# Strassen up-projection: two of the weight sums formed by accumulating DMAs when a group is loaded

A Trainium2 kernel in Tile, reviewed for correctness before it was run.

## The reference

~~~python
import jax, jax.numpy as jnp
from jax import lax
import numpy as np
D_MODEL = 1024
BATCH = 1
SEQ = 512
DEPTH = 2
HEAD_DIM = 64
FOX_HEADS = 8
NSA_HEADS = 8
NSA_KV_HEADS = 2
NSA_GROUP = NSA_HEADS // NSA_KV_HEADS
CMP_BLOCK = 32
CMP_STRIDE = 16
CMP_HIDDEN = 4 * HEAD_DIM
SEL_BLOCK = 64
SEL_TOPK = 16
WINDOW = 512
Q_BLOCK = 128
ROPE_THETA = 500000.0
ROPE_DIM = HEAD_DIM // 4
D_FF = 4 * D_MODEL
RMS_EPS = 1e-6
FORGET_BIAS_INIT = 3.0
FORCE_SCORE = 1e6
NEG_BIG = -1e30
FOX_W = FOX_HEADS * HEAD_DIM
NSA_W = NSA_HEADS * HEAD_DIM
KV_W = NSA_KV_HEADS * HEAD_DIM
SPLITS = (FOX_W, FOX_W, FOX_W, FOX_HEADS, NSA_W, 6 * KV_W, 3 * NSA_HEADS, D_MODEL, D_MODEL)
D_IN = sum(SPLITS)
kernel_name = 'hybrid_fox_nsa_block'
def rmsnorm(x, g):
    xf = x.astype(jnp.float32)
    y = xf * lax.rsqrt(jnp.mean(xf * xf, axis=-1, keepdims=True) + RMS_EPS)
    return (y * g.astype(jnp.float32)).astype(x.dtype)
def partial_rope(t, pos):
    half = ROPE_DIM // 2
    inv = ROPE_THETA ** (-jnp.arange(half, dtype=jnp.float32) / half)
    ang = pos.astype(jnp.float32)[:, None] * inv[None, :]
    cos, sin = jnp.cos(ang), jnp.sin(ang)
    x1 = t[..., :half].astype(jnp.float32)
    x2 = t[..., half:ROPE_DIM].astype(jnp.float32)
    rot = jnp.concatenate([x1 * cos - x2 * sin, x2 * cos + x1 * sin], axis=-1)
    return jnp.concatenate([rot.astype(t.dtype), t[..., ROPE_DIM:]], axis=-1)
def to_heads(t, n):
    B, T, _ = t.shape
    return t.reshape(B, T, n, HEAD_DIM).transpose(0, 2, 1, 3)
def from_heads(o):
    B, H, T, dh = o.shape
    return o.transpose(0, 2, 1, 3).reshape(B, T, H * dh)
def n_cmp_blocks(T):
    return (T - CMP_BLOCK) // CMP_STRIDE + 1
def cmp_end_positions(T):
    return jnp.arange(n_cmp_blocks(T)) * CMP_STRIDE + CMP_BLOCK - 1
def cmp_to_sel_matrix(T):
    nc, n_sel = n_cmp_blocks(T), T // SEL_BLOCK
    cs = np.arange(nc) * CMP_STRIDE
    ce = cs + CMP_BLOCK
    ss = np.arange(n_sel) * SEL_BLOCK
    se = ss + SEL_BLOCK
    ov = np.clip(np.minimum(ce[:, None], se[None, :]) - np.maximum(cs[:, None], ss[None, :]), 0, None)
    return (ov / CMP_BLOCK).astype(np.float32)
def fox_attention(q, k, v, log_f):
    B, H, T, dh = q.shape
    c = jnp.cumsum(log_f, axis=-1)
    nb = T // Q_BLOCK
    qb = q.reshape(B, H, nb, Q_BLOCK, dh).transpose(2, 0, 1, 3, 4)
    cb = c.reshape(B, H, nb, Q_BLOCK).transpose(2, 0, 1, 3)
    kpos = jnp.arange(T)
    scale = HEAD_DIM ** -0.5
    def block(args):
        i, qi, ci = args
        qpos = i * Q_BLOCK + jnp.arange(Q_BLOCK)
        s = jnp.einsum('bhqd,bhkd->bhqk', qi, k, preferred_element_type=jnp.float32) * scale
        s = s + ci[..., :, None] - c[..., None, :]
        s = jnp.where(kpos[None, :] <= qpos[:, None], s, -jnp.inf)
        p = jax.nn.softmax(s, axis=-1)
        return jnp.einsum('bhqk,bhkd->bhqd', p.astype(v.dtype), v)
    out = lax.map(block, (jnp.arange(nb), qb, cb))
    return out.transpose(1, 2, 0, 3, 4).reshape(B, H, T, dh)
def compress_blocks(t, pos_emb, w1, b1, w2, b2):
    B, G, T, dh = t.shape
    nc = n_cmp_blocks(T)
    idx = np.arange(nc)[:, None] * CMP_STRIDE + np.arange(CMP_BLOCK)[None, :]
    blocks = t[:, :, idx, :] + pos_emb
    flat = blocks.reshape(B, G, nc, CMP_BLOCK * dh)
    return jax.nn.gelu(flat @ w1 + b1) @ w2 + b2
def nsa_attention(q, kc, vc, ks, vs, kw, vw):
    B, G, R, T, dh = q.shape
    n_sel = T // SEL_BLOCK
    top = min(SEL_TOPK, n_sel)
    nb = T // Q_BLOCK
    scale = HEAD_DIM ** -0.5
    cmp_end = cmp_end_positions(T)
    sel_map = jnp.asarray(cmp_to_sel_matrix(T))
    ks_blocks = ks.reshape(B, G, n_sel, SEL_BLOCK, dh)
    vs_blocks = vs.reshape(B, G, n_sel, SEL_BLOCK, dh)
    pad = ((0, 0), (0, 0), (WINDOW, 0), (0, 0))
    kw_pad = jnp.pad(kw, pad)
    vw_pad = jnp.pad(vw, pad)
    gather = jax.vmap(jax.vmap(lambda blocks, ix: blocks[ix]))
    qb = q.reshape(B, G, R, nb, Q_BLOCK, dh).transpose(3, 0, 1, 2, 4, 5)
    sel_ids = jnp.arange(n_sel)
    blk_start = sel_ids * SEL_BLOCK
    def block(args):
        i, qi = args
        q0 = i * Q_BLOCK
        qpos = q0 + jnp.arange(Q_BLOCK)
        s = jnp.einsum('bgrqd,bgnd->bgrqn', qi, kc, preferred_element_type=jnp.float32) * scale
        valid_c = cmp_end[None, :] <= qpos[:, None]
        p_c = jax.nn.softmax(jnp.where(valid_c, s, NEG_BIG), axis=-1) * valid_c
        o_c = jnp.einsum('bgrqn,bgnd->bgrqd', p_c.astype(vc.dtype), vc)
        imp = jnp.einsum('bgrqn,ns->bgqs', p_c, sel_map)
        future = blk_start[None, :] > qpos[:, None]
        forced = (sel_ids[None, :] == (qpos // SEL_BLOCK)[:, None]) | (sel_ids[None, :] == 0)
        imp = jnp.where(future, -1.0, jnp.where(forced, FORCE_SCORE, imp))
        _, idx = lax.top_k(imp, top)
        kg = gather(ks_blocks, idx).reshape(B, G, Q_BLOCK, top * SEL_BLOCK, dh)
        vg = gather(vs_blocks, idx).reshape(B, G, Q_BLOCK, top * SEL_BLOCK, dh)
        kpos = (idx[..., None] * SEL_BLOCK + jnp.arange(SEL_BLOCK)).reshape(B, G, Q_BLOCK, top * SEL_BLOCK)
        valid_s = kpos <= qpos[None, None, :, None]
        s = jnp.einsum('bgrqd,bgqkd->bgrqk', qi, kg, preferred_element_type=jnp.float32) * scale
        p_s = jax.nn.softmax(jnp.where(valid_s[:, :, None], s, -jnp.inf), axis=-1)
        o_s = jnp.einsum('bgrqk,bgqkd->bgrqd', p_s.astype(vg.dtype), vg)
        kwin = lax.dynamic_slice_in_dim(kw_pad, q0, WINDOW + Q_BLOCK, axis=2)
        vwin = lax.dynamic_slice_in_dim(vw_pad, q0, WINDOW + Q_BLOCK, axis=2)
        kpos_w = q0 - WINDOW + jnp.arange(WINDOW + Q_BLOCK)
        diff = qpos[:, None] - kpos_w[None, :]
        valid_w = (kpos_w[None, :] >= 0) & (diff >= 0) & (diff < WINDOW)
        s = jnp.einsum('bgrqd,bgkd->bgrqk', qi, kwin, preferred_element_type=jnp.float32) * scale
        p_w = jax.nn.softmax(jnp.where(valid_w, s, -jnp.inf), axis=-1)
        o_w = jnp.einsum('bgrqk,bgkd->bgrqd', p_w.astype(vwin.dtype), vwin)
        return o_c, o_s, o_w
    o_c, o_s, o_w = lax.map(block, (jnp.arange(nb), qb))
    unblock = lambda o: o.transpose(1, 2, 3, 0, 4, 5).reshape(B, G, R, T, dh)
    return unblock(o_c), unblock(o_s), unblock(o_w)
def hybrid_layer(x, norm_mix, w_in, b_forget, cmp_pos, cmp_w1, cmp_b1, cmp_w2, cmp_b2,
                 w_o_fox, w_o_nsa, w_out, norm_mlp, w_up, w_down):
    B, T, _ = x.shape
    h = rmsnorm(x, norm_mix)
    proj = h @ w_in
    q_a, k_a, v_a, f_a, q_b, kv_b, g_b, gate_a, gate_b = jnp.split(
        proj, np.cumsum(SPLITS)[:-1].tolist(), axis=-1)
    log_f = jax.nn.log_sigmoid((f_a + b_forget).astype(jnp.float32)).transpose(0, 2, 1)
    o_a = fox_attention(to_heads(q_a, FOX_HEADS), to_heads(k_a, FOX_HEADS), to_heads(v_a, FOX_HEADS), log_f)
    y_a = from_heads(o_a) @ w_o_fox
    pos = jnp.arange(T)
    q_n = partial_rope(to_heads(q_b, NSA_HEADS), pos).reshape(B, NSA_KV_HEADS, NSA_GROUP, T, HEAD_DIM)
    kc, vc, ks, vs, kw, vw = [to_heads(t, NSA_KV_HEADS) for t in jnp.split(kv_b, 6, axis=-1)]
    kc = compress_blocks(kc, cmp_pos[0], cmp_w1[0], cmp_b1[0], cmp_w2[0], cmp_b2[0])
    kc = partial_rope(kc, cmp_end_positions(T))
    vc = compress_blocks(vc, cmp_pos[1], cmp_w1[1], cmp_b1[1], cmp_w2[1], cmp_b2[1])
    ks = partial_rope(ks, pos)
    kw = partial_rope(kw, pos)
    o_c, o_s, o_w = nsa_attention(q_n, kc, vc, ks, vs, kw, vw)
    g = jax.nn.sigmoid(g_b).reshape(B, T, NSA_HEADS, 3).transpose(0, 2, 1, 3)
    g = g.reshape(B, NSA_KV_HEADS, NSA_GROUP, T, 3)
    o_n = g[..., 0:1] * o_c + g[..., 1:2] * o_s + g[..., 2:3] * o_w
    y_b = from_heads(o_n.reshape(B, NSA_HEADS, T, HEAD_DIM)) @ w_o_nsa
    mixed = jax.nn.sigmoid(gate_a) * y_a + jax.nn.sigmoid(gate_b) * y_b
    x = x + mixed @ w_out
    h = rmsnorm(x, norm_mlp)
    return x + jnp.square(jax.nn.relu(h @ w_up)) @ w_down
def setup_inputs(seed: int = 0) -> dict:
    key = jax.random.key(seed)
    ks = jax.random.split(key, 17)
    f32 = jnp.float32
    nrm = lambda k, shape, fan_in: jax.random.normal(k, shape, f32) * fan_in ** -0.5
    return {
        'x': jax.random.normal(ks[0], (BATCH, SEQ, D_MODEL), f32),
        'norm_mix': 1.0 + 0.02 * jax.random.normal(ks[1], (DEPTH, D_MODEL), f32),
        'w_in': nrm(ks[2], (DEPTH, D_MODEL, D_IN), D_MODEL),
        'b_forget': FORGET_BIAS_INIT + 0.1 * jax.random.normal(ks[3], (DEPTH, FOX_HEADS), f32),
        'cmp_pos': 0.02 * jax.random.normal(ks[4], (DEPTH, 2, CMP_BLOCK, HEAD_DIM), f32),
        'cmp_w1': nrm(ks[5], (DEPTH, 2, CMP_BLOCK * HEAD_DIM, CMP_HIDDEN), CMP_BLOCK * HEAD_DIM),
        'cmp_b1': 0.02 * jax.random.normal(ks[6], (DEPTH, 2, CMP_HIDDEN), f32),
        'cmp_w2': nrm(ks[7], (DEPTH, 2, CMP_HIDDEN, HEAD_DIM), CMP_HIDDEN),
        'cmp_b2': 0.02 * jax.random.normal(ks[8], (DEPTH, 2, HEAD_DIM), f32),
        'w_o_fox': nrm(ks[9], (DEPTH, FOX_W, D_MODEL), FOX_W),
        'w_o_nsa': nrm(ks[10], (DEPTH, NSA_W, D_MODEL), NSA_W),
        'w_out': nrm(ks[11], (DEPTH, D_MODEL, D_MODEL), D_MODEL),
        'norm_mlp': 1.0 + 0.02 * jax.random.normal(ks[12], (DEPTH, D_MODEL), f32),
        'w_up': nrm(ks[13], (DEPTH, D_MODEL, D_FF), D_MODEL),
        'w_down': 0.5 * nrm(ks[14], (DEPTH, D_FF, D_MODEL), D_FF),
        'norm_final': 1.0 + 0.02 * jax.random.normal(ks[15], (D_MODEL,), f32),
    }
def reference(x, norm_mix, w_in, b_forget, cmp_pos, cmp_w1, cmp_b1, cmp_w2, cmp_b2,
              w_o_fox, w_o_nsa, w_out, norm_mlp, w_up, w_down, norm_final):
    for l in range(DEPTH):
        x = hybrid_layer(x, norm_mix[l], w_in[l], b_forget[l], cmp_pos[l], cmp_w1[l], cmp_b1[l],
                         cmp_w2[l], cmp_b2[l], w_o_fox[l], w_o_nsa[l], w_out[l],
                         norm_mlp[l], w_up[l], w_down[l])
    return rmsnorm(x, norm_final)
_drawn_inputs = setup_inputs
def setup_inputs(seed=0):
    import zlib
    import numpy as np
    out = dict(_drawn_inputs(seed))
    spreads = {}
    factors = {'norm_mix': 6.233,
     'b_forget': 3.511,
     'cmp_pos': 8.0,
     'cmp_b1': 8.0,
     'cmp_b2': 7.141,
     'norm_mlp': 3.565,
     'norm_final': 2.855}
    for name, (base, spread) in spreads.items():
        noise = np.random.default_rng([zlib.crc32(name.encode()), seed]).standard_normal(out[name].shape)
        drawn = base * np.exp(spread * noise) if base else spread * noise
        out[name] = __import__('jax').numpy.asarray(drawn.astype(out[name].dtype))
    for name, factor in factors.items():
        out[name] = (out[name] * factor).astype(out[name].dtype)
    return out
~~~

## The kernel before

This version passed the check below.

Parts that the change does not touch are left out, as marked.

~~~python
from collections import deque
from contextlib import ExitStack
import numpy as np
import concourse.bacc as bacc
import concourse.bass as bass
import concourse.tile as tile
from concourse import mybir
from concourse.bass_utils import run_bass_kernel_spmd
F32 = mybir.dt.float32
F32R = mybir.dt.float32r
AF = mybir.ActivationFunctionType
OP = mybir.AluOpType
AX = mybir.AxisListType
L = 2
D = 1024
T = 512
KT = D // 128
NB = T // 128
HD = 64
NEG = -1e30
BIG = 3.0e38
SWAP = [8, 9, 10, 11, 12, 13, 14, 15, 0, 1, 2, 3, 4, 5, 6, 7] + list(range(16, 32))
C_QA, C_KA, C_VA, C_F, C_QB = 0, 512, 1024, 1536, 1544
C_KC, C_VC, C_KS, C_VS, C_KW, C_VW = (2056 + 128 * i for i in range(6))
C_G, C_GA, C_GB = 2824, 2848, 3872
COLS = dict(b1=4, b2k=1, pos_k=16, pos_v=16, w2k=256, w2v=128, bf=8, b2v=64)
OFF, N_SMALL = {}, 0
# ... lines 28 to 30 left out
CONST = dict(ident=128, tri=128, mask=512, cmask=128, rowv=4, ccmp=64, scmp=64)
COFF, N_CONST = {}, 0
# ... lines 33 to 66 left out
def layout(a):
    d = {}
    d["xT"] = np.ascontiguousarray(a["x"].reshape(T, D).T.reshape(KT, 128, T))
    wb, wva, wg2, wo, wout, wup, wdn, wd2, w1, small = ([] for _ in range(10))
    for l in range(L):
        w = a["w_in"][l]
# ... lines 73 to 88 left out
        wout.append(col_blocks(a["w_out"][l]))
        wup.append(col_blocks(a["w_up"][l]))
        wdn.append(col_blocks(a["w_down"][l][3072:]))
        b = a["w_down"][l][:3072].reshape(6, 4, 128, 4, 2, 128)
# ... lines 93 to 96 left out
        s["b2k"] = np.tile(a["cmp_b2"][l, 0], 2)[:, None]
# ... lines 98 to 106 left out
    d["wb"], d["wva"], d["wg2"], d["wo"] = st(wb), st(wva), st(wg2), st(wo)
    d["wout"], d["wup"], d["wdn"], d["wd2"], d["w1"], d["small"] = (
        st(v) for v in (wout, wup, wdn, wd2, w1, small))
    c = constants()
    d["const"] = np.ascontiguousarray(np.concatenate([c[n] for n in CONST], axis=1), dtype=np.float32)
# ... lines 112 to 120 left out
class Body:
    def __init__(self, ctx, tc, nc, a):
        self.tc, self.nc, self.a = tc, nc, a
        P = lambda name, bufs, **kw: ctx.enter_context(tc.tile_pool(name=name, bufs=bufs, **kw))
# ... lines 125 to 128 left out
    BUFS = dict(raw=2, wh=2, wl=2, uh=8, ul=8, oh=8, ol=8, va=4, kd=2, q2=3, vn=1, e=2, t2=12, tmp=3,
                hl=1, r=1, crs=1, small=1, cc=1, s4=6, big=1, kcz=1, g4=2)
    def t(self, tag, shape, dt=F32, name=None):
        return self.sb.tile(shape, dt, name=name or tag, tag=tag, bufs=self.BUFS[tag])
    def p(self, tag):
        return self.ps.tile([128, 512], F32, name="ps_" + tag, tag=tag, bufs=2)
    def fetch(self):
        if self.plan:
            src, n, *tag = self.plan.popleft()
            tag = tag[0] if tag else self.raws.popleft() if self.raws else "raw"
            raw = self.t(tag, [128, 1024], name="raw")
            self.nc.sync.dma_start(raw[:, :n], src)
            self.loaded.append((raw, src, n))
    def convert(self):
        nc = self.nc
        if not self.loaded:
            self.fetch()
        if not self.loaded:
            return
        raw, src, n = self.loaded.popleft()
        if self.spots:
            h, lo = self.spots.popleft()
        else:
            h = self.t("wh", [128, 1024], F32R)
            lo = self.t("wl", [128, 1024], F32R)
        nc.scalar.copy(h[:, :n], raw[:, :n])
        nc.vector.tensor_tensor(lo[:, :n], raw[:, :n], h[:, :n].bitcast(F32), op=OP.subtract)
        self.split.append((h, lo, src, n))
        self.fetch()
# ... lines 158 to 181 left out
    LEAD = 1
# ... lines 183 to 194 left out
    def sumsq(self, x, acc, last=False):
# ... lines 196 to 207 left out
        o = self.t("tmp", [128, T], name="acc")[:, :n]
        (nc.vector if last else nc.gpsimd).tensor_tensor(o, s, acc[0], op=OP.add)
        return [o]
    def table(self, f, after):
        self.nc.scalar.activation(self.t("s4", [128, 1], name="warm"), after[:, :1], f)
    def rstd(self, acc, tags=("O", "O"), wait=iter(()), exp=True, copy=True):
        nc = self.nc
        n = acc[0].shape[-1] // 128
        ps = self.p(tags[0])
        for b in range(n):
            for i, t in enumerate(acc):
                nc.tensor.matmul(ps[:, 2 * b:2 * b + 2], t[:, b * 128:(b + 1) * 128],
                                 self.ones2, start=i == 0, stop=i == len(acc) - 1)
        v, s, y, z = (self.t("s4", [128, NB], name=k)[:, :n] for k in "vsyz")
        nc.vector.tensor_scalar(v, ps[:, 0:2 * n:2], 1.0 / D, 1e-6, op0=OP.mult, op1=OP.add)
        nc.scalar.activation(s, v, AF.Sqrt)
        if exp:
# ... lines 225 to 228 left out
        rc = self.t("g4", [128, NB], name="rcol")[:, :n]
        nc.vector.scalar_tensor_tensor(rc, z, 1.5, y, op0=OP.add, op1=OP.mult)
        for _ in range(2):
            next(wait, None)
# ... lines 233 to 239 left out
        if not copy:
            R = self.t("r", [128, T], name="R")[:, :128 * n]
            nc.scalar.copy(R, ps)
            return rows(tags[2]), R
        R = self.t("r", [128, T], name="R")[:, :128 * n]
# ... lines 245 to 278 left out
    def roped(self, ps):
# ... lines 280 to 284 left out
        nc.vector.tensor_tensor(sh, sh, self.CRS[:, 1], op=OP.mult)
        nc.vector.tensor_tensor(o, o, sh, op=OP.add)
        return o
    def scaled(self, ps):
# ... lines 289 to 297 left out
    def k_pair(self, x, fox=None):
        hl = self.hilo(x, 1.0)
        kd = self.t("kd", [128, 2, 2, T], F32R)
        for e in range(2):
            for f in range(2):
                self.nc.sync.dma_start(kd[f * 64:(f + 1) * 64, e].bitcast(F32),
                                         hl[e * 64:(e + 1) * 64].bitcast(F32))
            if fox is not None:
                h = 2 * fox + e
                self.nc.sync.dma_start(kd[64:66, e, 1].bitcast(F32), self.CC[h:h + 33:32].bitcast(F32))
        return kd
    def q_pair(self, x, fox=False):
        hl = self.hilo(x, 0.125)
        q2 = self.t("q2", [128, 2, T], F32R)
        for e in range(2):
            for f in range(2):
                self.nc.sync.dma_start(q2[f * 64:(f + 1) * 64, e].bitcast(F32),
                                         hl[e * 64:(e + 1) * 64, f].bitcast(F32))
        if not fox:
            return q2
        qx = []
        for e in range(2):
            t = self.t(("oh", "ol")[e], [128, T], F32R, name="qx")
            self.nc.gpsimd.memset(t[64:128].bitcast(F32), 0.0)
            self.nc.gpsimd.memset(t[64:66].bitcast(F32), 1.0)
            self.nc.sync.dma_start(t[:64].bitcast(F32), hl[e * 64:(e + 1) * 64, 0].bitcast(F32))
            qx.append(t)
        return q2, qx
    def scores(self, u):
        nc = self.nc
        q, k = u["q"](), u["k"]()
        E = self.t("e", [128, 1280], name="E")
        sm = self.t("s4", [128, NB], name="sm")
        u["E"] = []
        for i in range(NB):
# ... lines 333 to 340 left out
            e = E[:, 64 * i * (i + 1):64 * (i + 1) * (i + 2)]
            mx = self.t("s4", [128, 1], name="mx")
            nc.vector.tensor_tensor_reduce(e, ps[:, :n], self.mask[:, T - n:], -1.0, BIG, OP.add, OP.min, mx)
            nc.scalar.activation(e, e, AF.Exp, bias=mx, scale=-1.0, accum_out=sm[:, i:i + 1])
            u["E"].append(e)
            yield
        r = self.t("s4", [128, NB], name="rr")
        nc.vector.reciprocal(r, sm)
        if "gate" in u:
# ... lines 350 to 353 left out
    def transposes(self, u):
        nc = self.nc
        E = u["E"]
        u["pt"] = []
        for g in range(3):
# ... lines 359 to 365 left out
            n = 128 * len(todo)
            h = self.t("t2", [128, T], F32R, name="pth")
            lo = self.t("t2", [128, T], F32R, name="ptl")
            o = 0
            if g == 2:
# ... lines 371 to 377 left out
    def values(self, u):
# ... lines 379 to 381 left out
        O = u["O"][0]
# ... lines 383 to 431 left out
    def compress(self, kc, vc, small, l):
        nc, a = self.nc, self.a
        A = []
        for x, pos in ((kc, "pos_k"), (vc, "pos_v")):
            t = [self.t("t2", [128, 8, 2, 32], name="ca") for _ in range(2)]
            v = x.rearrange("p (n j r) -> p r j n", j=8, r=2)
            for half in range(2):
# ... lines 439 to 449 left out
        def load(c):
            for i in range(2 if c < 8 else 0):
                raw = self.t(("oh", "ol")[i], [128, T], name="w1")
                nc.sync.dma_start(raw, a["w1"][l, i, c].rearrange("p j m -> p (j m)"))
                loaded.append(raw)
        load(0)
        load(1)
# ... lines 457 to 473 left out
        for c in range(2):
            nc.tensor.transpose(pt[:, c * 128:(c + 1) * 128], h[:, c * 128:(c + 1) * 128], self.ident)
        bias = self.t("s4", [128, 4], name="bias")
        nc.vector.tensor_add(bias, pt[:, 31:256:64], small[:, OFF["b1"]:OFF["b1"] + 4])
        g = self.t("tmp", [128, 4, 64], name="g")
# ... lines 479 to 481 left out
        nc.vector.tensor_mul(x3, g, g)
        nc.vector.tensor_scalar(x3, x3, 0.044715, 1.0, op0=OP.mult, op1=OP.add)
        nc.vector.tensor_mul(x3, x3, g)
        nc.scalar.activation(x3, x3, AF.Tanh, scale=float(np.sqrt(2.0 / np.pi)))
        G = self.t("tmp", [128, 4, 64], name="G")
        nc.vector.scalar_tensor_tensor(G, x3, 1.0, g, op0=OP.add, op1=OP.mult)
        G = G.rearrange("p (c i) n -> p c i n", c=2)
        Gv = self.t("tmp", [128, 2, 2, 4, 32], name="Gv")
# ... lines 490 to 515 left out
        for hk in range(2):
            nc.vector.scalar_tensor_tensor(v[:, hk], pv[:, hk * 64:hk * 64 + 64], 0.5, b2v, op0=OP.mult, op1=OP.add)
        for k in range(4):
            s = slice(32 * k, 32 * k + 32)
# ... lines 520 to 522 left out
    def cmp_probs(self, hk, q2):
# ... lines 524 to 545 left out
        z = self.t("s16", [128, 16])
        nc.vector.tensor_reduce(z, x3, AX.X, OP.add)
        nc.vector.reciprocal(z, z)
        gt = self.gates[:, :, 0, 4 * hk:4 * hk + 4]
# ... lines 550 to 556 left out
        for f in range(2):
            c = self.t("t2", [128, T], F32R, name="cp")
            s, o = (slice(64 * e, 64 * e + 64) for e in (f, 1 - f))
            nc.scalar.copy(c[s], pt[s])
# ... lines 561 to 566 left out
    def setup(self):
        nc, a = self.nc, self.a
        self.ct = self.cp.tile([128, N_CONST], F32, name="ct")
        nc.sync.dma_start(self.ct, a["const"])
        self.load_small(0)
        self.ident = self.const("ident")
        self.mask = self.const("mask")
        self.CC = self.cp.tile([40, T], F32R, name="CC")
        nc.vector.memset(self.CC.bitcast(F32), 0.0)
        self.kcz = self.cp.tile([128, 2, 2, 224], F32R, name="kcz")
        nc.gpsimd.memset(self.kcz.bitcast(F32), 0.0)
        self.vz = self.cp.tile([128, 2, 2, 128], F32R, name="vz")
        nc.gpsimd.memset(self.vz.bitcast(F32), 0.0)
    def forget(self, z):
        nc = self.nc
        f = [self.t("s32", [128, 32], name="f") for _ in range(5)]
        e, s, s2, p, m = f
        nc.vector.scalar_tensor_tensor(e, z, -1.0, z, op0=OP.mult, op1=OP.min)
        nc.scalar.activation(e, e, AF.Exp)
        nc.vector.tensor_scalar(s, e, 2.0, None, op0=OP.add)
        nc.vector.reciprocal(s, s)
        nc.vector.tensor_mul(s, s, e)
        nc.vector.tensor_mul(s2, s, s)
        nc.vector.tensor_scalar(p, s2, 1.0 / 15, None, op0=OP.mult)
        for c in (13, 11, 9, 7, 5, 3):
            nc.vector.scalar_tensor_tensor(p, p, 1.0 / c, s2, op0=OP.add, op1=OP.mult)
        nc.vector.scalar_tensor_tensor(p, p, 1.0, s, op0=OP.add, op1=OP.mult)
        nc.vector.tensor_scalar(m, z, 0.0, None, op0=OP.min)
        nc.vector.scalar_tensor_tensor(p, p, 2.0, m, op0=OP.mult, op1=OP.subtract)
# ... lines 596 to 611 left out
    def order(self, l):
# ... lines 613 to 633 left out
        yield from ((flat(a["wout"][l, m]), 1024) for m in range(8))
        yield from ((flat(a["wup"][l, j]), 1024) for j in range(self.PLAIN))
        yield from ((a["wd2"][l, c, m], 1024, *(("crs",) if 4 * c + m > 5 else ())) for c in range(6) for m in range(4))
        yield from ((flat(a["wdn"][l, m]), 1024, *(("crs",) if m == 0 else ())) for m in range(8))
    def layer(self, l, u):
# ... lines 639 to 652 left out
        VF = []
# ... lines 654 to 661 left out
        VN = self.t("vn", [128, NB, 4, 128], F32R)
        z = self.t("z", [128, NB, 8])
        th = self.t("th", [128, NB, 24])
        rch = self.t("s4", [128, NB], name="rch")
        nc.vector.tensor_scalar(rch, rc, 0.5, None, op0=OP.mult)
        for b in range(NB):
            pv = g2[b][:, :256].rearrange("p (h d) -> p h d", h=4)
            r = rc[:, b:b + 1]
            nc.vector.scalar_tensor_tensor(z[:, b], g2[b][:, 256:264], r, small[:, OFF["bf"]:OFF["bf"] + 8],
                                           op0=OP.mult, op1=OP.add)
            nc.scalar.activation(th[:, b], g2[b][:, 264:288], AF.Tanh, scale=rch[:, b:b + 1])
            nc.scalar.activation(VN[:, b, :, :64], pv, AF.Copy, scale=r)
            nc.vector.scalar_tensor_tensor(VN[:, b, :, 64:], pv, r, VN[:, b, :, :64].bitcast(F32),
                                           op0=OP.mult, op1=OP.subtract)
        self.gates = gt = self.t("gates", [128, NB, 3, 8])
        nc.vector.tensor_scalar(gt, th.rearrange("p b (h c) -> p b c h", c=3), 0.5, 0.5, op0=OP.mult, op1=OP.add)
        for b in range(NB):
            nc.vector.tensor_scalar(gt[:, b, 0], gt[:, b, 0], self.const("rowv")[:, b:b + 1], None, op0=OP.mult)
        self.CRS = self.t("crs", [128, 2, T])
        nc.sync.dma_start(self.CRS, a["rope"])
        for i in range(2):
            nc.gpsimd.tensor_tensor(self.CRS[:, i], self.CRS[:, i], R, op=OP.mult)
        self.forget(z.rearrange("p b h -> p (b h)"))
        st = {}
# ... lines 686 to 721 left out
        MA = [self.t("va", [128, 2, T], name="ma") for _ in range(4)]
        ya = [st["oa", p] for p in range(4)]
        def nsa_units(h):
            p, e = divmod(h, 2)
            hk, r = divmod(h, 4)
            O = [None]
# ... lines 728 to 751 left out
        def gated(m0):
# ... lines 753 to 755 left out
            for m in (m0, m0 + 1):
                yield from half(0, m, w)
                nc.vector.scalar_tensor_tensor(MA[m // 2][:, m % 2], st["ga", m], 1.0, st["y"],
                                               op0=OP.add, op1=OP.mult)
        def fill2():
            yield from cmp_gen(0)
# ... lines 762 to 784 left out
        for m in range(8):
# ... lines 786 to 788 left out
            t, y = st["gb", m], MA[m // 2][:, m % 2]
            nc.vector.scalar_tensor_tensor(t, t, 1.0, st["y"], op0=OP.add, op1=OP.mult)
            nc.vector.tensor_add(y, y, t)
            if m % 2:
                mix()
        for m in range(4):
            mix()
        x = [self.t("t2", [128, T], name="x") for _ in range(KT)]
        for k in range(KT):
            nc.scalar.dma_start(x[k], self.x_src[k])
# ... lines 799 to 809 left out
    PLAIN = 8
    def mlp(self, l, x, u, acc, gm):
        nc, a = self.nc, self.a
        R = None
# ... lines 814 to 834 left out
        S = Strassen(self, l, x, gm)
        D = downs()
# ... lines 837 to 839 left out
        for j in range(self.PLAIN):
            ps = self.bank()
            w = self.weights(a["wup"][l, j].rearrange("p k c -> p (k c)"))
            run(self.gemm(ps, w, 0, u))
            if R is None and j == 0:
                pend.append(ps)
                continue
            if R is None:
                R, _ = self.rstd(acc, (self.turn_tag(), self.turn_tag()))
                prep = S.prepare(R)
                for p in pend:
                    act(p)
            act(ps)
            for _ in range(3):
                next(prep, None)
        conv = S.convert(g0)
        for i in range(12):
            next(D)()
            if i < 7:
                next(prep, None)
                next(prep, None)
            elif i == 7:
                run(prep)
            else:
                next(conv, None)
                next(conv, None)
            if i == 10:
                S.load(g0 + 1)
        run(conv)
        for g, n in zip(range(g0, 16), (2, 2, 3, 3, 4, 4, 4, 4, 4, 3, 1, 0)):
            S.load(g + 2)
            S.unit(g, D, n, acts)
        for d in D:
            d()
        u_next = []
        acts = acts[24:]
        if l + 1 < L:
            acc = []
            self.load_small(l + 1)
            for m in range(8):
                ps = self.bank()
                w = self.weights(a["wdn"][l, m].rearrange("p k c -> p (k c)"))
                run(self.gemm(ps, w, 0, acts))
                nc.vector.tensor_add(x[m], x[m], ps)
                acc = self.sumsq(x[m], acc, m == 7)
                u_next.append(self.make_u(x[m], self.gain[:, 16 * l + 16:16 * l + 24], m))
                nc.scalar.dma_start(self.xs[m], x[m])
        else:
            self.last(x, acts, a["wdn"][l])
        self.acc = acc
        return u_next
    def last(self, x, acts, wdn):
        nc, a = self.nc, self.a
        n = T // 2
        spots = []
        for _ in range(2):
            t = self.t("kd", [128, 2, 1024], F32R, name="wkd")
            spots.append((t[:, 0], t[:, 1]))
        for tag in ("va", "va", "q2"):
            spots.append(tuple(self.t(tag, [128, 1024], F32R, name="w" + tag) for _ in range(2)))
        t = self.t("vn", [128, 2, 1024], F32R, name="wvn")
        spots.append((t[:, 0], t[:, 1]))
        spots = deque(spots)
        self.spots = spots
        ws = []
        xs = [[(h[:, s], lo[:, s]) for h, lo in acts] for s in (slice(0, n), slice(n, T))]
        def weigh():
            ws.append(self.weights(wdn[len(ws)].rearrange("p k c -> p (k c)")))
        def products(f, m):
            if f == 0 and m:
                weigh()
            ps = self.bank()[:, :n]
            if f == 0 and m == 0:
                weigh()
                yield from self.gemm(ps, ws[0], 0, xs[f][:7], ks=7, stop=False)
                p1 = self.bank()[:, :n]
                weigh()
                yield from self.gemm(p1, ws[1], 0, xs[f][:7], ks=7, stop=False)
                yield from self.gemm(ps, ws[0], 7, xs[f][7:], ks=1, start=False)
                add(f, 0, ps)
                yield from self.gemm(p1, ws[1], 7, xs[f][7:], ks=1, start=False)
                add(f, 1, p1)
            else:
                yield from self.gemm(ps, ws[m], 0, xs[f])
                add(f, m, ps)
        def add(f, m, ps):
            xm = x[m][:, f * n:(f + 1) * n]
            nc.vector.tensor_add(xm, xm, ps)
            acc[f] = self.sumsq(xm, acc[f], m == 7 and ("sum", "apart")[f])
            nc.scalar.activation(xm, xm, AF.Copy, scale=self.gain[:, 32 + m:33 + m])
        def out(f, wait):
            tags = [self.turn_tag() for _ in range(2 + f)]
            R, r = self.rstd(acc[f], tags, wait=wait, exp=False, copy=f == 0)
            for k, w in ((0, 2), (6, 1), (2, 2), (7, 1), (4, 1), (5, 1)):
                y = self.t("t2", [128, 2, n], name="y")[:, :w]
                for j in range(w):
                    pool = k > 5 or f == 0 and j
                    (nc.gpsimd if pool else nc.vector).tensor_tensor(
                        y[:, j], x[k + j][:, f * n:(f + 1) * n], r if f and pool else R, op=OP.mult)
                (nc.scalar if f and k > 5 else nc.sync).dma_start(a["yT"][f, :, k:k + w], y)
        acc = [[], []]
        run(chain(*[products(0, m) for m in (0, 2, 3, 4, 5, 6, 7)]))
        rest = chain(*[products(1, m) for m in range(8)])
        for _ in range(6):
            next(rest)
        out(0, rest)
        run(rest)
        out(1, iter(()))
    FOX_FILL = 1.8
    NSA_FILL = 0.95
    BUFS.update(zz=4)
    WARM = 10
    def load_small(self, l):
        if l < L:
            self.small = self.t("small", [128, N_SMALL])
            self.nc.sync.dma_start(self.small, self.a["small"][l])
    def first_u(self, u, k):
        x = self.t("t2", [128, T], name="x")
        self.nc.sync.dma_start(x, self.a["xT"][k])
        u.append(self.make_u(x, self.gain[:, :8], k))
        return x
    def go(self):
        nc, a = self.nc, self.a
        self.gain = self.cp.tile([128, 40], F32, name="gain")
        nc.scalar.dma_start(self.gain, a["gain"])
        self.ones2 = self.cp.tile([128, 2], F32, name="ones")
        nc.vector.memset(self.ones2, 1.0)
        ones = self.t("tmp", [128, 128], name="ones")
        nc.vector.memset(ones, 1.0)
        ps = self.p("PT")
        for _ in range(self.WARM):
            nc.tensor.matmul(ps[:, :128], ones, ones, start=True, stop=True)
        warm = self.t("s4", [128, 1], name="warm")
        nc.scalar.activation(warm, ones[:, :1], AF.Exp)
        self.xs = [self.dp.tile([128, T], F32, name=f"xs{k}") for k in range(KT)]
        self.x_src = [a["xT"][k] for k in range(KT)]
        self.acc, u = [], []
        self.plan = deque(x for l in range(L) for x in self.order(l))
        self.loaded, self.split = deque(), deque()
        self.raws = deque(("e", "e"))
        for l in range(L):
            u = self.layer(l, u)
            self.x_src = self.xs
class Strassen:
    def __init__(self, body, l, x, gm):
        self.b, self.nc, self.l, self.x, self.gm = body, body.nc, l, x, gm
        self.raw, self.ops = {}, {}
    def prepare(self, R):
        b, nc = self.b, self.nc
        k12 = [b.t("kd", [128, 2, 2, 2, 256], F32R, name="t12") for _ in range(2)]
        k34 = [b.t("va", [128, 2, 2, 256], F32R, name="t34") for _ in range(4)]
        t = b.t("vn", [128, 2, 2, 2, 256], F32R, name="b1")
        k1 = [t[:, 0], t[:, 1]] + [b.t("q2", [128, 2, 2, 256], F32R, name="b1") for _ in range(2)]
        k22 = [b.t(tag, [128, 2, 2, 256], F32R, name="b22") for tag in ("q2", "hl")]
        t1, t2 = ([k12[p // 2][:, p % 2, i] for p in range(4)] for i in range(2))
        t3, t4 = ([k34[p][:, i] for p in range(4)] for i in range(2))
        n11, b21 = ([k1[p][:, i] for p in range(4)] for i in range(2))
        self.xs = [n11, t1, t2, t4, t3, b21, [k22[p // 2][:, p % 2] for p in range(4)]]
        V, A = nc.vector, nc.scalar
        f = lambda ap: ap.bitcast(F32)
        def rest(o, x, sign=1.0):
            if sign == 1.0:
                V.tensor_tensor(o[..., 1, :], x, f(o[..., 0, :]), op=OP.subtract)
            else:
                V.scalar_tensor_tensor(o[..., 1, :], x, sign, f(o[..., 0, :]), op0=OP.mult, op1=OP.subtract)
        for p in range(4):
            q = []
            for i in (p, p + 4):
                t = b.t("t2", [128, T], name="bs")
                V.scalar_tensor_tensor(t, self.x[i], self.gm[:, i:i + 1], R, op0=OP.mult, op1=OP.mult)
                q.append(t)
                yield
            (b11, b12), (x21, b22) = ((t[:, :256], t[:, 256:]) for t in q)
            t12, t34 = (b.t("t2", [128, 2, 256], name="ts") for _ in range(2))
            V.tensor_tensor(t12[:, 0], b12, b11, op=OP.subtract)
            V.tensor_tensor(t12[:, 1], b22, t12[:, 0], op=OP.subtract)
            yield
            V.tensor_tensor(t34[:, 0], b12, b22, op=OP.subtract)
            V.tensor_tensor(t34[:, 1], x21, t12[:, 1], op=OP.subtract)
            yield
            o12, o34, o22 = k12[p // 2][:, p % 2], k34[p], k22[p // 2][:, p % 2]
            A.copy(o12[:, :, 0], t12)
            A.copy(o34[:, :, 0], t34)
            A.activation(n11[p][:, 0], b11, AF.Copy, scale=-1.0)
            A.copy(b21[p][:, 0], x21)
            A.activation(o22[:, 0], b22, AF.Copy, scale=-1.0)
            rest(o12, t12)
            yield
            rest(o34, t34)
            yield
            rest(n11[p], b11, -1.0)
            rest(b21[p], x21)
            yield
            rest(o22, b22, -1.0)
            yield
    def load(self, g):
        if g < 16:
            b = self.b
            self.raw[g] = []
            for m in (2 * g + 1, 2 * g):
                t = b.t(("e", "raw")[g % 2], [128, 1024], name="raw")
                self.nc.sync.dma_start(t, b.a["wup"][self.l, m].rearrange("p k c -> p (k c)"))
                self.raw[g].append(t)
    def convert(self, g):
        if g == 16:
            return
        b, nc = self.b, self.nc
        r1, r2 = self.raw.pop(g)
        a11, a12, a21, a22 = r1[:, :512], r1[:, 512:], r2[:, :512], r2[:, 512:]
        s1, s2, s3, s4 = (b.t("t2", [128, 512], name="s") for _ in range(4))
        G = nc.gpsimd
        G.tensor_tensor(s1, a21, a22, op=OP.add)
        G.tensor_tensor(s3, a11, a21, op=OP.add)
        ops = self.ops[g] = []
        for i, src in enumerate((a11, s1, s2, a22, s3, a12, s4)):
            if i == 2:
                nc.vector.tensor_tensor(s2, s1, a11, op=OP.add)
                nc.vector.tensor_tensor(s4, s2, a12, op=OP.add)
            h = b.t("uh", [128, 512], F32R, name="sh")
            lo = b.t("ul", [128, 512], F32R, name="sl")
            nc.scalar.copy(h, src)
            nc.vector.tensor_tensor(lo, src, h.bitcast(F32), op=OP.subtract)
            ops.append((h, lo))
            yield
    def product(self, ps, g, i, new):
        h, lo = self.ops[g][i]
        for p in range(4):
            c = slice(p * 128, (p + 1) * 128)
            x = self.xs[i][p]
            mm = lambda o, w, x, **kw: self.nc.tensor.matmul(o, w, x, skip_group_check=True, **kw)
            mm(ps, h[:, c], x.rearrange("p a c -> p (a c)"), start=new and p == 0, stop=False)
            mm(ps[:, :256], lo[:, c], x[:, 0], start=False, stop=p == 3)
    def unit(self, g, D, n, acts):
        b, nc = self.b, self.nc
        V, A = nc.vector, nc.scalar
        conv = self.convert(g + 1)
        places = iter({1: (1,), 2: (0, 1), 3: (1, 2, 3), 4: (0, 1, 2, 3)}.get(n, ()))
        place = [next(places, None)]
        here = iter(range(4))
        def between():
            if next(here) == place[0]:
                place[0] = next(places, None)
                next(D)()
        def product(i, onto=None):
            ps = b.bank() if onto is None else onto
            self.product(ps, g, i, onto is None)
            return ps
        m = product(0)
        y = b.t("zz", [128, 2, 512], name="y")
        A.copy(y[:, 0], m)
        next(conv, None)
        p5 = product(1)
        z = b.t("zz", [128, 2, 512], name="z")
        A.copy(z[:, 1], p5)
        next(conv, None)
        between()
        product(2, m)
        A.activation(y[:, 1], m, AF.Copy, scale=-1.0)
        next(conv, None)
        p4 = product(3)
        A.copy(z[:, 0], p4)
        next(conv, None)
        between()
        product(4, m)
        V.tensor_tensor(z, z, m[:, None, :].to_broadcast([128, 2, 512]), op=OP.add)
        tags = ("uh", "ul") if self.l == L - 1 and g > 13 else ("oh", "ol")
        self.act(self.halves(z), acts, tags)
        next(conv, None)
        p2 = product(5)
        V.tensor_tensor(y[:, 0], p2, y[:, 0], op=OP.subtract)
        next(conv, None)
        between()
        product(6, p5)
        V.tensor_tensor(y[:, 1], y[:, 1], p5, op=OP.subtract)
        self.act(self.halves(y), acts, tags)
        next(conv, None)
        between()
        for _ in conv:
            pass
    def halves(self, y):
        v = y.rearrange("p k (a c) -> p k a c", a=2)
        c = y[:, 0]
        self.nc.vector.tensor_tensor(c.rearrange("p (k c) -> p k c", k=2), v[:, :, 0], v[:, :, 1], op=OP.add)
        return c
    def act(self, c, acts, tags):
        b, nc = self.b, self.nc
        h, lo = (b.t(tag, [128, T], F32R, name=n) for tag, n in zip(tags, ("oh", "ol")))
        nc.scalar.activation(c, c, AF.Relu)
        nc.scalar.activation(c, c, AF.Square)
        nc.scalar.copy(h, c)
        nc.gpsimd.tensor_tensor(lo, c, h.bitcast(F32), op=OP.subtract)
        acts.append((h, lo))
def chain(*gens):
    for g in gens:
        yield from g
def alternate(a, b):
    live = [a, b]
    while live:
        for g in list(live):
            try:
                next(g)
            except StopIteration:
                live.remove(g)
            else:
                yield
def build(arrays):
    nc = bacc.Bacc("TRN2", target_bir_lowering=False, num_devices=1, dynamic_dma_scratch_size=1024)
    a = {k: nc.dram_tensor(k, v.shape, mybir.dt.from_np(v.dtype), kind="ExternalInput").ap()
         for k, v in arrays.items()}
    a["yT"] = nc.dram_tensor("yT", (2, 128, KT, T // 2), F32, kind="ExternalOutput").ap()
    with tile.TileContext(nc) as tc, ExitStack() as ctx:
        Body(ctx, tc, nc, a).go()
    return nc
def kernel(**inputs):
    arrays = layout({k: np.asarray(v) for k, v in inputs.items()})
    nc = build(arrays)
    r = run_bass_kernel_spmd(nc, [arrays], core_ids=[0])
    y = np.asarray(r.results[0]["yT"])
    return np.ascontiguousarray(y.transpose(0, 3, 2, 1)).reshape(1, T, D)
~~~

## The change

In each Strassen group, two of the four weight combinations, a21+a22 and a11+a21, were formed by GpSimd adds in `convert`. They now come from accumulating DMAs issued from the GpSimd queue as part of `load`. The first sum is built in place over the a21 half of `r2`. The second starts as a fresh copy of a21 in its own tile and has a11 added to it, so `convert` needs only two temporaries and GpSimd does less arithmetic.

~~~diff
--- before.py
+++ after.py
@@ -1039,18 +1039,21 @@
             for m in (2 * g + 1, 2 * g):
                 t = b.t(("e", "raw")[g % 2], [128, 1024], name="raw")
                 self.nc.sync.dma_start(t, b.a["wup"][self.l, m].rearrange("p k c -> p (k c)"))
                 self.raw[g].append(t)
+            r1, r2 = self.raw[g]
+            s3 = b.t("t2", [128, 512], name="s")
+            self.nc.sync.dma_start(s3, b.a["wup"][self.l, 2 * g].rearrange("p k c -> p (k c)")[:, :512])
+            self.nc.gpsimd.dma_start(r2[:, :512], r2[:, 512:], accum_op=OP.add)
+            self.nc.gpsimd.dma_start(s3, r1[:, :512], accum_op=OP.add)
+            self.raw[g].append(s3)
     def convert(self, g):
         if g == 16:
             return
         b, nc = self.b, self.nc
-        r1, r2 = self.raw.pop(g)
-        a11, a12, a21, a22 = r1[:, :512], r1[:, 512:], r2[:, :512], r2[:, 512:]
-        s1, s2, s3, s4 = (b.t("t2", [128, 512], name="s") for _ in range(4))
-        G = nc.gpsimd
-        G.tensor_tensor(s1, a21, a22, op=OP.add)
-        G.tensor_tensor(s3, a11, a21, op=OP.add)
+        r1, r2, s3 = self.raw.pop(g)
+        a11, a12, s1, a22 = r1[:, :512], r1[:, 512:], r2[:, :512], r2[:, 512:]
+        s2, s4 = (b.t("t2", [128, 512], name="s") for _ in range(2))
         ops = self.ops[g] = []
         for i, src in enumerate((a11, s1, s2, a22, s3, a12, s4)):
             if i == 2:
                 nc.vector.tensor_tensor(s2, s1, a11, op=OP.add)
~~~

## The check

The check is the build for the chip, then a run in the instruction-level simulator with its race detector on. The run must end, and the outputs must be finite and agree with the reference within bounds. The ways it can end:

A. it passes
B. a data race: two accesses to the same memory (SBUF, PSUM or DRAM) that nothing orders, a PSUM bank conflict among them
C. a semaphore race: a wait that different increments can meet, or an increment or clear that is not ordered with a wait and can change what the wait sees
D. deadlock or hang: instructions wait on each other for ever, whether the build finds the cycle, the simulator stops, or the run times out
E. NaN or inf turns up in an output or on the way
F. wrong values: finite, but they differ from the reference by more than the check allows
G. a read of memory that was never written or still holds another tile's data, or an access out of bounds
H. the build refuses the kernel: no space, an operand or instruction that the hardware rules do not allow, or a check of the builder such as low-precision accumulation
I. the chip stops the program with an error

## The review, before the run

**Algebra.** `r2[:, :512]` holds a21 and receives `r2[:, 512:]`, which is a22, so it becomes s1. `s3` is loaded from the first 512 columns of block `2 * g`, which is a21, and receives `r1[:, :512]`, which is a11. Nothing later needs plain a21. The operand tuple `(a11, s1, s2, a22, s3, a12, s4)` keeps its order and meaning. These are fp32 adds of the same two values, so the numerics are unchanged.

**Legality.** Accumulation during DMA is allowed only from GpSimd, as the Trainium skill's page "DMA: Bandwidth & Descriptors" says, and both accumulates are on `nc.gpsimd`. Source and destination are fp32 `[128, 512]`. The halves of `r2` are disjoint. The kernel reserves only `dynamic_dma_scratch_size=1024`. Each DMA has 128 rows of 2 KiB, about nine write descriptors per engine, so overflow looks unlikely.

**Ordering.** The plain loads into `r1`, `r2` and `s3`, the accumulates, and the reads in `convert` are all accesses to tracked tiles, so they get semaphores. `s3` rereads DRAM, so it does not depend on the overwritten a21. No race or unwritten read appears.

**Raw slots.** The `("e", "raw")[g % 2]` alternation is unchanged. Each tag has two slots, and each group uses two.

**Slots of tag `t2`.** There are 12. `x = [self.t("t2", [128, T], name="x") for _ in range(KT)]` holds eight through the whole MLP, because the down projections still add into `x[m]` at the end. Four remain.

In steady state, `S.load(g + 2)` takes one for s3(g+2), s3(g+1) is still live, and `convert(g+1)` takes s2 and s4. That is exactly four and it fits.

The prologue is the doubtful place. `conv = S.convert(g0)` pops `raw[g0]`, yet the visible calls load only `g0 + 1` and later. `S` is created just before the three hidden lines that precede the plain loop, so `S.load(g0)` must stand there. s3(g0) is therefore first written before any `t2` tile of `prepare`.

`prepare` then needs four `t2` tiles at once for p = 0:
- `q[0]` supplies b11 and b12.
- `q[1]` supplies x21 and b22.
- `t12` is read by `V.tensor_tensor(t34[:, 1], x21, t12[:, 1], op=OP.subtract)`.
- `t34` is first written by `V.tensor_tensor(t34[:, 0], b12, b22, op=OP.subtract)`.

The count is 8 x + 1 s3 + q0 + q1 + t12 = 12, so `t34` is the thirteenth.

No holder can leave first:
- q0 and q1 are inputs of the write that is waiting.
- t12 is needed by the second half of `t34`.
- The x tiles live until the down projections finish.
- s3(g0) is released only after its split at i == 4 in `convert(g0)`.

That split needs the fifth `uh` tile. It follows the third in first-write order, and the third is filled from s2. s2 is itself a `t2` tile first written after every `t2` tile of `prepare`. The circle is t34 → s3 release → fifth `uh` → third `uh` → s2 → after t34.

Reordering across engines cannot break it, since first writes within a tag keep code order. The old code put all four sums in `convert`, after `prepare` had drained, so four free slots sufficed.

**Escape.** A hidden raise of `t2` above 12 would remove the cycle. The listed tags already add up to roughly 219 KiB per partition of 224 KiB, so there is little room for it.

**Least trust:** `s3 = b.t("t2", [128, 512], name="s")` inside `load`, for the first group.

Chances: A 7%, B 1%, C 1%, D 84%, E 0.5%, F 2%, G 1%, H 3%, I 0.5%.

Forecast: D.

## The result

The version deadlocked.

~~~text
DeadlockException: Deadlock detected!
Tile raw_5027 (needed by I-5028, InstDMACopy from kernel.py::140) is waiting for a slot of tag 'crs' of pool 'sb' (bufs=1); all of that tag's slots are held by raw_4973.
Tile raw_5070 (needed by I-5071, InstDMACopy from kernel.py::1041) is waiting for a slot of tag 'e' of pool 'sb' (bufs=2); all of that tag's slots are held by raw_4398, raw_4400.
Tile ts_4523 (needed by I-4564, InstTensorTensor from kernel.py::1017) is waiting for a slot of tag 't2' of pool 'sb' (bufs=12); all of that tag's slots are held by bs_4518, bs_4520, s_4402, ts_4522, x_4062, x_4063, x_4064, x_4065, x_4066, x_4067, x_4068, x_4069.
Tile wh_5023 (needed by I-5025, InstTensorCopy from kernel.py::154) is waiting for a slot of tag 'wh' (without tag= or offset=, a tile's tag is its name) of pool 'sb' (bufs=2); all of that tag's slots are held by wh_4935, wh_4969.
Tile ps_O_4992 (needed by I-4993, InstMatmult from kernel.py::175) is waiting for a slot of tag 'O' of pool 'ps' (bufs=2); all of that tag's slots are held by ps_O_4825, ps_O_4913.
Tile ps_mm_5016 (needed by I-5017, InstMatmult from kernel.py::175) is waiting for a slot of tag 'mm' of pool 'ps' (bufs=2); all of that tag's slots are held by ps_mm_4842, ps_mm_4928.
Tile ps_S_5052 (needed by I-5053, InstMatmult from kernel.py::175) is waiting for a slot of tag 'S' of pool 'ps' (bufs=2); all of that tag's slots are held by ps_S_4868, ps_S_4948.
Tile raw_5227 (needed by I-5228, InstDMACopy from kernel.py::1041) is waiting for a slot of tag 'raw' (without tag= or offset=, a tile's tag is its name) of pool 'sb' (bufs=2); all of that tag's slots are held by raw_5044, raw_5046.
If the tiles on a line above must be live at the same time, raise bufs= for their tag or give some of them another tag.
  line 1158, in kernel: nc = build(arrays)
  line 1153, in build: with tile.TileContext(nc) as tc, ExitStack() as ctx:
~~~

## The repair

A later version passed the same check. Against the failing version:

~~~diff
--- before.py
+++ after.py
@@ -1035,27 +1035,33 @@
     def load(self, g):
         if g < 16:
             b = self.b
             self.raw[g] = []
             for m in (2 * g + 1, 2 * g):
                 t = b.t(("e", "raw")[g % 2], [128, 1024], name="raw")
                 self.nc.sync.dma_start(t, b.a["wup"][self.l, m].rearrange("p k c -> p (k c)"))
                 self.raw[g].append(t)
             r1, r2 = self.raw[g]
-            s3 = b.t("t2", [128, 512], name="s")
-            self.nc.sync.dma_start(s3, b.a["wup"][self.l, 2 * g].rearrange("p k c -> p (k c)")[:, :512])
+            if g > b.PLAIN // 2:
+                self.raw[g].append(self.third(g))
             self.nc.gpsimd.dma_start(r2[:, :512], r2[:, 512:], accum_op=OP.add)
-            self.nc.gpsimd.dma_start(s3, r1[:, :512], accum_op=OP.add)
-            self.raw[g].append(s3)
+    def third(self, g):
+        b = self.b
+        s3 = b.t("t2", [128, 512], name="s")
+        self.nc.sync.dma_start(s3, b.a["wup"][self.l, 2 * g].rearrange("p k c -> p (k c)")[:, :512])
+        self.nc.gpsimd.dma_start(s3, self.raw[g][0][:, :512], accum_op=OP.add)
+        return s3
     def convert(self, g):
         if g == 16:
             return
         b, nc = self.b, self.nc
+        if len(self.raw[g]) == 2:
+            self.raw[g].append(self.third(g))
         r1, r2, s3 = self.raw.pop(g)
         a11, a12, s1, a22 = r1[:, :512], r1[:, 512:], r2[:, :512], r2[:, 512:]
         s2, s4 = (b.t("t2", [128, 512], name="s") for _ in range(2))
         ops = self.ops[g] = []
         for i, src in enumerate((a11, s1, s2, a22, s3, a12, s4)):
             if i == 2:
                 nc.vector.tensor_tensor(s2, s1, a11, op=OP.add)
                 nc.vector.tensor_tensor(s4, s2, a12, op=OP.add)
             h = b.t("uh", [128, 512], F32R, name="sh")
~~~

## Which parts matter

Each of these was run through the same check:

- only the part of the repair at lines 1044 to 1048 (from `s3 = b.t("t2", [128, 512], name="s")`) of the failing version: was refused by the build ("ValueError: not enough values to unpack (expected 3, got 2) /   line 981, in go: u = self.layer(l, u) /   line 809, in layer: return self.mlp(l, x, u, acc, gm)")
- only the part of the repair at lines 1053 to 1053 (from `r1, r2, s3 = self.raw.pop(g)`) of the failing version: deadlocked, as before

## Why

The fault is the tile that `load` now takes from tag `t2`: `s3 = b.t("t2", [128, 512], name="s")`. For the first Strassen group it is written before `prepare` and last read after `prepare`, so it holds a slot across code that needs every free slot.

The first group is g0 = 4. The plan covers `PLAIN = 8` plain weight blocks, which are groups 0 to 3, and `zip(range(g0, 16), ...)` pairs with twelve counts.

**Code order.** `S.load(g0)` itself lies in lines left out. The message places it: `raw_4398` and `raw_4400` hold tag `e`, the tag of even groups, and `s_4402` is numbered before `bs_4518`. After that load come the trips of `prepare`, which are over by `run(prep)` when `i == 7`. `convert(g0)` first advances at `i == 8`.

**Count.** Tag `t2` has 12 slots.
- Eight are held by `x_4062` to `x_4069`. `x[m]` is still updated by the final down projections.
- One is held by `s_4402`, the first group's `s3`.
- Three are held by `bs_4518`, `bs_4520` and `ts_4522`.

The waiter is `ts_4523`, wanted at line 1017. Counting back from `load`, that line is `V.tensor_tensor(t34[:, 0], b12, b22, op=OP.subtract)`. It is the thirteenth tile. The first trip of `prepare` already asks for thirteen.

**Cycle.** Three holders cannot leave first: the two `bs` tiles are inputs of the waiting instruction, and `t12` is read by the next line. The fourth, `s3`, stands earlier in the code than the waiter but is released only by its split at `i == 4` of `convert(g0)`, which stands later.

That split writes the fifth `uh` tile. It must follow the third, which is filled from `s2`. `s2` is itself a `t2` tile whose first write comes after `t34`. So `t34` waits for `s3`, and the release of `s3` waits for `t34`.

The two `e` and `raw` lines raised at line 1041 fit this. The raw tiles of a group are freed only by its `convert`. The lines for `crs`, `wh` and the PSUM tags concern down products. Their exact link to the cycle runs through code left out and is not settled.

**Repair.** In `load`, `if g > b.PLAIN // 2:` keeps the early `s3` only for groups after g0. In `convert`, `if len(self.raw[g]) == 2:` makes g0's `s3` there, after `prepare` in code order. `prepare` then has its four slots again. The peak afterwards is four: `s3` of two groups, plus `s2` and `s4`.

The slot count and the check are unchanged, so this cures the fault by shortening a lifetime.

The runs of parts agree. The `load` part alone leaves two entries for g0, and the build stops at `r1, r2, s3 = self.raw.pop(g)`. The `convert` part alone never finds a list of length two and deadlocks as before. Both parts are needed.

The in-place accumulate `self.nc.gpsimd.dma_start(r2[:, :512], r2[:, 512:], accum_op=OP.add)` stays in `load` for every group in the passing version, and the `s3` accumulate stays too. Neither causes the fault. The shift in issue order between them was not run alone, and nothing in the count depends on it.

The message does not name the layer. In the code shown, the count is the same for both.

## On a chip

No program reaches a chip, because the deadlock is raised while the kernel is built, as the traceback ending in `build` shows. The wait is a true cycle over slots and not a strict checker's objection, but no chip run is shown.

## The review in hindsight

The forecast was right, and the deciding step was counting `t2` at the first trip of `prepare` and not only in the steady state: "8 x + 1 s3 + q0 + q1 + t12 = 12, so `t34` is the thirteenth". The message lists exactly those twelve holders and that waiter.

The review then showed that no holder could leave. It followed `s3` through the fifth and third `uh` tiles to `s2`, which the tag's write order places behind `t34`. That closed the way out by reordering.

`S.load(g0)` was in lines left out. The review inferred it from `conv = S.convert(g0)` popping `raw[g0]` while the visible calls load only later groups. The tile numbers bear this out.

Its steady-state count of "exactly four and it fits" is supported by the repaired version, which keeps that pattern for the later groups and passes. Its one open escape, more than 12 slots, is closed by `bufs=12` in the message. No real flaw shows.

## What to carry to other kernels

When a temporary's first write moves from the consumer to an earlier prefetch, recount its tag over the tiles already live and everything the code writes between the new first write and the last read. Do this for the first trip as well as the steady state. Here the steady state fitted exactly, while the first prefetch straddled a phase that already used every slot. Dropping two temporaries from one function need not lower the peak if another tile of the same tag now lives longer.
